# Top-k threshold search in the attention projection: counting for two query tiles moves to the Scalar engine, with inverted accept logic and a final one-ulp correction

A Trainium2 kernel in raw Bass, reviewed for correctness before it was run.

## The reference

~~~python
import jax, jax.numpy as jnp
from jax import lax
import numpy as np
D_MODEL = 1024
BATCH = 1
SEQ = 1024
DEPTH = 2
DEC_BATCH = 1
DEC_SEQ = 32
PAST_LEN = 512
CHUNK = 64
N_MIXERS = 2
N_ATT = (DEPTH + N_MIXERS - 1) // N_MIXERS
N_REC = DEPTH // N_MIXERS
EPS = 1e-6
N_HEADS = 8
ATT_WIDTH = D_MODEL
HEAD_DIM = ATT_WIDTH // N_HEADS
N_KV_HEADS = 2
GROUP = N_HEADS // N_KV_HEADS
KV_WIDTH = N_KV_HEADS * HEAD_DIM
IDX_HEADS = 8
IDX_DIM = 128
MAX_SELECT = 256
QBLK = 128
ROPE_THETA = 10000.0
ATT_SCALE = HEAD_DIM ** -0.5
IDX_SCALE = (IDX_HEADS * IDX_DIM) ** -0.5
ATT_IN = 2 * ATT_WIDTH + 2 * KV_WIDTH + IDX_HEADS * IDX_DIM + IDX_DIM + IDX_HEADS
REC_HEADS = 8
REC_DK = 128
REC_DV = D_MODEL // REC_HEADS
REC_KW = REC_HEADS * REC_DK
REC_WIDTH = REC_HEADS * REC_DV
REC_IN = 2 * REC_KW + 2 * REC_WIDTH
kernel_name = 'dsa_hgrn2_streaming_step'
def split_cols(p, sizes):
    out = []
    off = 0
    for s in sizes:
        out.append(p[..., off:off + s])
        off += s
    return out
def rmsnorm(x, w):
    xf = x.astype(jnp.float32)
    y = xf * lax.rsqrt(jnp.mean(xf * xf, axis=-1, keepdims=True) + EPS)
    return (y * w.astype(jnp.float32)).astype(x.dtype)
def rope(x, pos):
    half = x.shape[-1] // 2
    inv = ROPE_THETA ** (-jnp.arange(half, dtype=jnp.float32) / half)
    ang = pos.astype(jnp.float32)[:, None] * inv[None, :]
    cos = jnp.cos(ang)[None, :, None, :]
    sin = jnp.sin(ang)[None, :, None, :]
    xf = x.astype(jnp.float32)
    x1, x2 = xf[..., :half], xf[..., half:]
    return jnp.concatenate([x1 * cos - x2 * sin, x2 * cos + x1 * sin], axis=-1).astype(x.dtype)
def attn_project(hn, w_in, pos):
    B, L, _ = hn.shape
    p = hn @ w_in
    q, k, v, z, qi, ki, wi = split_cols(p, [ATT_WIDTH, KV_WIDTH, KV_WIDTH, ATT_WIDTH, IDX_HEADS * IDX_DIM, IDX_DIM, IDX_HEADS])
    q = rope(q.reshape(B, L, N_HEADS, HEAD_DIM), pos)
    k = rope(k.reshape(B, L, N_KV_HEADS, HEAD_DIM), pos)
    v = v.reshape(B, L, N_KV_HEADS, HEAD_DIM)
    qi = rope(qi.reshape(B, L, IDX_HEADS, IDX_DIM), pos)
    ki = rope(ki.reshape(B, L, 1, IDX_DIM), pos)[:, :, 0]
    return q, k, v, z, qi, ki, wi
def dsa_attend(q, qi, wi, q_pos, k, v, ki, k_pos, n_sel):
    B, T = q.shape[:2]
    f32 = jnp.float32
    idx_logits = jnp.einsum('bthd,bsd->bths', qi.astype(f32), ki.astype(f32))
    score = jnp.einsum('bth,bths->bts', wi.astype(f32) * IDX_SCALE, jax.nn.relu(idx_logits))
    q_chunk = q_pos // CHUNK
    admissible = (k_pos[None, :] // CHUNK) <= q_chunk[:, None]
    score = jnp.where(admissible[None], score, -jnp.inf)
    _, sel = lax.top_k(score, n_sel)
    valid = (k_pos[sel] // CHUNK) <= q_chunk[None, :, None]
    take = jax.vmap(lambda rows, ids: rows[ids])
    k_sel = take(k, sel)
    v_sel = take(v, sel)
    qg = q.reshape(B, T, N_KV_HEADS, GROUP, HEAD_DIM)
    logits = jnp.einsum('btkgd,btskd->btkgs', qg, k_sel).astype(f32) * ATT_SCALE
    logits = jnp.where(valid[:, :, None, None, :], logits, -jnp.inf)
    probs = jax.nn.softmax(logits, axis=-1).astype(v.dtype)
    o = jnp.einsum('btkgs,btskd->btkgd', probs, v_sel)
    return o.reshape(B, T, N_HEADS, HEAD_DIM)
def attn_out(o, z, w_out):
    B, L = o.shape[:2]
    return (o.reshape(B, L, ATT_WIDTH) * jax.nn.silu(z)) @ w_out
def attn_prompt(hn, w_in, w_out):
    B, L, _ = hn.shape
    pos = jnp.arange(L, dtype=jnp.int32)
    q, k, v, z, qi, ki, wi = attn_project(hn, w_in, pos)
    n_sel = min(MAX_SELECT, L // 4)
    def block(b):
        start = b * QBLK
        sl = lambda a: lax.dynamic_slice_in_dim(a, start, QBLK, axis=1)
        qpos = start + jnp.arange(QBLK, dtype=jnp.int32)
        return dsa_attend(sl(q), sl(qi), sl(wi), qpos, k, v, ki, pos, n_sel)
    o = lax.map(block, jnp.arange(L // QBLK, dtype=jnp.int32))
    o = jnp.moveaxis(o, 0, 1).reshape(B, L, N_HEADS, HEAD_DIM)
    return attn_out(o, z, w_out), k, v, ki
def attn_sample(hn, w_in, w_out, ck, cv, cki):
    B, T, _ = hn.shape
    past = ck.shape[1]
    pos = past + jnp.arange(T, dtype=jnp.int32)
    q, k, v, z, qi, ki, wi = attn_project(hn, w_in, pos)
    k_all = jnp.concatenate([ck.astype(k.dtype), k], axis=1)
    v_all = jnp.concatenate([cv.astype(v.dtype), v], axis=1)
    ki_all = jnp.concatenate([cki.astype(ki.dtype), ki], axis=1)
    k_pos = jnp.arange(past + T, dtype=jnp.int32)
    n_sel = min(MAX_SELECT, (past + T) // 4)
    o = dsa_attend(q, qi, wi, pos, k_all, v_all, ki_all, k_pos, n_sel)
    return attn_out(o, z, w_out), k, v, ki
def rec_project(hn, w_in, lb):
    B, L, _ = hn.shape
    p = hn @ w_in
    q, fp, vi, z = split_cols(p, [REC_KW, REC_KW, REC_WIDTH, REC_WIDTH])
    f = lb + (1.0 - lb) * jax.nn.sigmoid(fp.astype(jnp.float32))
    q = jax.nn.silu(q.astype(jnp.float32)).reshape(B, L, REC_HEADS, REC_DK)
    g = jnp.log(f).reshape(B, L, REC_HEADS, REC_DK)
    k = (1.0 - f).reshape(B, L, REC_HEADS, REC_DK)
    v = vi.astype(jnp.float32).reshape(B, L, REC_HEADS, REC_DV)
    return q, k, v, g, z
def rec_chunk(S0, q, k, v, g):
    C = q.shape[1]
    b = jnp.cumsum(g, axis=1)
    causal = jnp.tril(jnp.ones((C, C), dtype=bool))
    diff = jnp.minimum(b[:, :, None] - b[:, None, :], 0.0)
    decay = jnp.where(causal[None, :, :, None, None], jnp.exp(diff), 0.0)
    scores = jnp.einsum('bthk,bshk,btshk->bhts', q, k, decay)
    o = jnp.einsum('bhts,bshv->bthv', scores, v) + jnp.einsum('bthk,bhkv->bthv', q * jnp.exp(b), S0)
    b_last = b[:, -1]
    S = jnp.exp(b_last)[..., None] * S0 + jnp.einsum('bshk,bshv->bhkv', k * jnp.exp(b_last[:, None] - b), v)
    return o, S
def rec_out(o, z, gnorm, w_out, dtype):
    B, L = o.shape[:2]
    o = o * lax.rsqrt(jnp.mean(o * o, axis=-1, keepdims=True) + EPS) * gnorm.astype(jnp.float32)
    o = o.reshape(B, L, REC_WIDTH) * jax.nn.silu(z.astype(jnp.float32))
    return o.astype(dtype) @ w_out
def rec_prompt(hn, w_in, w_out, gnorm, lb):
    B, L, _ = hn.shape
    q, k, v, g, z = rec_project(hn, w_in, lb)
    S0 = jnp.zeros((B, REC_HEADS, REC_DK, REC_DV), jnp.float32)
    n = L // CHUNK
    to_chunks = lambda a: jnp.moveaxis(a.reshape((B, n, CHUNK) + a.shape[2:]), 1, 0)
    def step(S, xs):
        o, S = rec_chunk(S, *xs)
        return S, o
    S, o = lax.scan(step, S0, (to_chunks(q), to_chunks(k), to_chunks(v), to_chunks(g)))
    o = jnp.moveaxis(o, 0, 1).reshape(B, L, REC_HEADS, REC_DV)
    return rec_out(o, z, gnorm, w_out, hn.dtype), S.astype(hn.dtype)
def rec_sample(hn, w_in, w_out, gnorm, lb, S0):
    q, k, v, g, z = rec_project(hn, w_in, lb)
    o, S = rec_chunk(S0.astype(jnp.float32), q, k, v, g)
    return rec_out(o, z, gnorm, w_out, hn.dtype), S.astype(S0.dtype)
def setup_inputs(seed: int = 0) -> dict:
    key = jax.random.key(seed)
    ks = jax.random.split(key, 14)
    nrm = lambda kk, shape, scale: jax.random.normal(kk, shape, jnp.float32) * scale
    return {
        'x_prompt': nrm(ks[0], (BATCH, SEQ, D_MODEL), 1.0),
        'x_sample': nrm(ks[1], (DEC_BATCH, DEC_SEQ, D_MODEL), 1.0),
        'cache_k': nrm(ks[2], (N_ATT, DEC_BATCH, PAST_LEN, N_KV_HEADS, HEAD_DIM), 1.0),
        'cache_v': nrm(ks[3], (N_ATT, DEC_BATCH, PAST_LEN, N_KV_HEADS, HEAD_DIM), 1.0),
        'cache_kidx': nrm(ks[4], (N_ATT, DEC_BATCH, PAST_LEN, IDX_DIM), 1.0),
        'state_rec': nrm(ks[5], (N_REC, DEC_BATCH, REC_HEADS, REC_DK, REC_DV), 0.3),
        'norm_w': 1.0 + nrm(ks[6], (DEPTH, D_MODEL), 0.02),
        'final_norm_w': 1.0 + nrm(ks[7], (D_MODEL,), 0.02),
        'att_w_in': nrm(ks[8], (N_ATT, D_MODEL, ATT_IN), D_MODEL ** -0.5),
        'att_w_out': nrm(ks[9], (N_ATT, ATT_WIDTH, D_MODEL), ATT_WIDTH ** -0.5),
        'rec_w_in': nrm(ks[10], (N_REC, D_MODEL, REC_IN), D_MODEL ** -0.5),
        'rec_w_out': nrm(ks[11], (N_REC, REC_WIDTH, D_MODEL), REC_WIDTH ** -0.5),
        'rec_gnorm_w': 1.0 + nrm(ks[12], (N_REC, REC_HEADS, REC_DV), 0.02),
        'rec_lb_logits': nrm(ks[13], (N_REC, REC_KW), 0.5),
    }
def reference(x_prompt, x_sample, cache_k, cache_v, cache_kidx, state_rec, norm_w, final_norm_w,
              att_w_in, att_w_out, rec_w_in, rec_w_out, rec_gnorm_w, rec_lb_logits):
    p_lb = jax.nn.softmax(rec_lb_logits.astype(jnp.float32), axis=0)
    lb = jnp.cumsum(p_lb, axis=0) - p_lb[0]
    h = x_prompt
    kp, vp, kip, sp = [], [], [], []
    for i in range(DEPTH):
        j = i // N_MIXERS
        hn = rmsnorm(h, norm_w[i])
        if i % N_MIXERS == 0:
            out, k, v, ki = attn_prompt(hn, att_w_in[j], att_w_out[j])
            kp.append(k)
            vp.append(v)
            kip.append(ki)
        else:
            out, s = rec_prompt(hn, rec_w_in[j], rec_w_out[j], rec_gnorm_w[j], lb[j])
            sp.append(s)
        h = h + out
    y_prompt = rmsnorm(h, final_norm_w)
    h = x_sample
    ks_, vs_, kis_, ss_ = [], [], [], []
    for i in range(DEPTH):
        j = i // N_MIXERS
        hn = rmsnorm(h, norm_w[i])
        if i % N_MIXERS == 0:
            out, k, v, ki = attn_sample(hn, att_w_in[j], att_w_out[j], cache_k[j], cache_v[j], cache_kidx[j])
            ks_.append(k)
            vs_.append(v)
            kis_.append(ki)
        else:
            out, s = rec_sample(hn, rec_w_in[j], rec_w_out[j], rec_gnorm_w[j], lb[j], state_rec[j])
            ss_.append(s)
        h = h + out
    y_sample = rmsnorm(h, final_norm_w)
    k_prompt = jnp.stack(kp)
    v_prompt = jnp.stack(vp)
    kidx_prompt = jnp.stack(kip)
    state_rec_prompt = jnp.stack(sp)
    k_sample = jnp.stack(ks_)
    v_sample = jnp.stack(vs_)
    kidx_sample = jnp.stack(kis_)
    state_rec_sample = jnp.stack(ss_)
    return (y_prompt, y_sample, k_prompt, v_prompt, kidx_prompt, state_rec_prompt,
            k_sample, v_sample, kidx_sample, state_rec_sample)
_drawn_inputs = setup_inputs
def setup_inputs(seed=0):
    import zlib
    import numpy as np
    out = dict(_drawn_inputs(seed))
    spreads = {}
    factors = {'state_rec': 7.621, 'final_norm_w': 2.863, 'rec_gnorm_w': 5.538}
    for name, (base, spread) in spreads.items():
        noise = np.random.default_rng([zlib.crc32(name.encode()), seed]).standard_normal(out[name].shape)
        drawn = base * np.exp(spread * noise) if base else spread * noise
        out[name] = __import__('jax').numpy.asarray(drawn.astype(out[name].dtype))
    for name, factor in factors.items():
        out[name] = (out[name] * factor).astype(out[name].dtype)
    return out
~~~

## The kernel before

This version passed the check below.

Parts that the change does not touch are left out, as marked.

~~~python
from contextlib import ExitStack
import numpy as np
import concourse.bass as bass
from concourse import mybir
ALU = mybir.AluOpType
ACT = mybir.ActivationFunctionType
AX = mybir.AxisListType
F32 = mybir.dt.float32
F32R = mybir.dt.float32r
BF16 = mybir.dt.bfloat16
U32 = mybir.dt.uint32
U8 = mybir.dt.uint8
P = 128
D = 1024
KT = D // P
SEQ, DEC, PAST = 1024, 32, 512
T = SEQ + DEC
NT = (T + P - 1) // P
SAMPLE = NT - 1
CW = T // 3
EPS = 1e-6
HEADS, KVH, GROUP, HD = 8, 2, 4, 128
IH = 8
ATT_SCALE = HD ** -0.5
IDX_SCALE = (IH * 128) ** -0.5
SEL_PROMPT, SEL_SAMPLE = 256, (PAST + DEC) // 4
BLK = 64
KEYS_S = PAST + DEC
FAR = -3.0e38
OFF = 1.0e30
Q0, K0, V0, Z0, QI0, KI0, WI0 = 0, 1024, 1280, 1536, 2560, 3584, 3712
WI_TILE = WI0 + IH - P
W_SLOTS = 3
TILES = [KI0, WI_TILE] + [QI0 + P * i for i in range(IH)] + [K0 + P * i for i in range(2 * KVH)]
for _i in range(HEADS):
    TILES += [Z0 + P * _i, Q0 + P * _i]
RH, DK, DV = 8, 128, 128
REC_Q, REC_F, REC_V, REC_Z = range(4)
REC_TILES = [(_part, _head) for _head in range(RH) for _part in (REC_F, REC_Q, REC_V, REC_Z)]
REC_SLOTS = 3
LEVELS = 6
G_FLOOR = 1.0e-19
def rows(t):
    return DEC if t == SAMPLE else P
def span(t):
    return slice(t * P, t * P + rows(t))
def keys(t):
    return KEYS_S if t == SAMPLE else P * (t + 1)
class Space:
# ... lines 50 to 56 left out
BIG = KT * T * 4
def build(nc, io):
    with ExitStack() as ctx:
        def sem(name):
            return ctx.enter_context(nc.semaphore(name))
        ps = [ctx.enter_context(nc.psum_tensor(f"bank{i}", [P, 512], F32)) for i in range(4)]
        wide = ctx.enter_context(nc.psum_tensor("wide", [P, 4, 512], F32))
# ... lines 64 to 70 left out
        S = dict(io=io, sem=sem, ps=ps, wide=wide, ident=ident, columns=columns, half=half, stats=stats,
# ... lines 72 to 84 left out
        S["q_dram"] = nc.dram_tensor("q_rotated", (HEADS, HD, T), F32, kind="Internal").ap()
        S["h_dram"] = nc.dram_tensor("residual", (T, D), F32, kind="Internal").ap()
        S["g_dram"] = nc.dram_tensor("gated", (RH, DV, T), F32, kind="Internal").ap()
# ... lines 88 to 123 left out
        final_out(nc, S)
def split_normed(dve, S, layer, bank, g, t, tr_ready, count, hi_done, lo_done, act_hi_done=None):
    r = rows(t)
    dve.wait_ge(tr_ready, count)
    x = bank.rearrange("p (k q) -> p k q", k=4)[:, :, 0:r]
    w = S["columns"][:, layer, 4 * g:4 * g + 4]
# ... lines 130 to 167 left out
def output_product(pe, S, g_parts, w_parts, t, n, u):
    return product(pe, S["ps"][u % 4][:], [lambda k, x=x: x[:, t % 2, k, :] for x in g_parts],
                   [lambda k, x=x: x[n][:, k, :] for x in w_parts])
def norm_stats_pool(pool, stats, half, t, squares_ready, count, pool_order, rstd_ready):
    r = rows(t)
    pool.wait_ge(squares_ready, count)
    pool.tensor_scalar(stats[0:r, 1, t:t + 1], stats[0:r, 0, t:t + 1], 1.0 / D, EPS, ALU.mult,
                       ALU.add).then_inc(pool_order, 1)
    pool.wait_ge(pool_order, t + 1)
    pool.tensor_tensor(stats[0:r, 2, t:t + 1], stats[0:r, 1, t:t + 1], half[0:r, :],
                       ALU.pow).then_inc(rstd_ready, 1)
def token_rows(io, t):
    if t == SAMPLE:
        return io["x_sample"][0]
    return io["x_prompt"][0, span(t), :]
def cached_keys(score):
    return score[:, 0:PAST // P * 384].rearrange("p (b c) -> p b c", b=PAST // P)
def input_norm(nc, S):
# ... lines 186 to 192 left out
    FIRST_WEIGHT = 3
# ... lines 194 to 199 left out
    with nc.Block() as block:
# ... lines 201 to 221 left out
        def _(act):
# ... lines 223 to 230 left out
            for t in range(NT):
# ... lines 232 to 235 left out
                act.activation(junk[0:r], xin[0:r, t % 3, :], ACT.Square,
                               accum_out=stats[0:r, 0, t:t + 1]).then_inc(squares_ready, 1)
                if t >= 2:
                    upper(t - 2)
# ... lines 240 to 252 left out
        def _(dve):
            def scale(t):
                r = rows(t)
                dve.wait_ge(rstd_ready, t + 1)
# ... lines 257 to 285 left out
def attention_project(nc, S, space):
# ... lines 287 to 298 left out
    for c, col in enumerate(tiles):
# ... lines 300 to 303 left out
        if col == WI_TILE:
            units += [("wi", c, part, None) for part in range(3)]
        elif col == V0:
            units += [("v", c, None, t) for t in range(NT)]
        elif col > V0 and col < Z0:
            continue
        elif Z0 <= col < QI0:
            units += [("gate", c, part, zT[:, (col - Z0) // P]) for part in range(3)]
        elif col < K0:
            units += [("q", c, part, col // P) for part in range(3)]
        else:
            target = kiT[:] if col == KI0 else qiT[:, (col - QI0) // P] if col >= QI0 else kT[:, (col - K0) // P]
            units += [("rope", c, part, target) for part in range(3)]
    N = len(units)
    dves = [u[0] == "rope" for u in units]
    n_act = list(range(N + 1))
    n_dve = [sum(dves[:i]) for i in range(N + 1)]
    n_rope = [sum(u[0] in ("rope", "q") for u in units[:i]) for i in range(N + 1)]
    n_q = [sum(u[0] == "q" for u in units[:i]) for i in range(N + 1)]
    n_score = [sum(u[0] == "score" for u in units[:i]) for i in range(N + 1)]
    last_wi = max(i for i, u in enumerate(units) if u[0] == "wi")
    first_score = next(i for i, u in enumerate(units) if u[0] == "score")
    last_of_tile = {u[1]: i for i, u in enumerate(units) if u[0] != "score"}
    second_v = tiles.index(V0) + 1
    last_of_tile[second_v] = last_of_tile[second_v - 1]
    assert (second_v - 1) % SLOTS + 1 == second_v % SLOTS
    after = {}
    for c in range(SLOTS, len(tiles)):
        after.setdefault(min(last_of_tile[c - SLOTS] + 2, last_of_tile[c - 1]), []).append(c)
    v_last = max(i for i, u in enumerate(units) if u[0] == "v")
    rows_before = {v_last + 4 + 3 * t: t for t in range(NT)}
    def rotated(i):
        kind, c, part, target = units[i]
        return relu[:, n_q[i] % 2, 0:CW] if kind == "q" else target[:, part * CW:(part + 1) * CW]
    const_in, cache_in, raw_in = S["tables_in"], S["cache_in"], S["raw_in"]
    cache_tr, cache_out = sem("cache_tr"), sem("cache_out")
    lo_done, wi_tr, wi_out = S["w_lo_done"], sem("wi_tr"), sem("wi_out")
    q_stored = [sem("q_stored0"), sem("q_stored1")]
    acc_ready = sem("acc_ready")
    act_read, dve_read = sem("act_read"), sem("dve_read")
    sin_done, cos_done, rope_done, ki_s_done = sem("sin_done"), sem("cos_done"), sem("rope_done"), sem("ki_s_done")
    scored, order = sem("scored"), sem("select_order")
    k_tr, k_out, stored, open_done = sem("k_tr"), sem("k_out"), [sem("stored0"), sem("stored1")], sem("open_done")
    v_stored = sem("v_stored")
    raw, w_hi, w_lo = S["w_raw"], S["w_hi"], S["w_lo"]
    w = (w_hi, w_lo)
    counts, limits, sel, bits, marks, ranks = (S[n] for n in ("counts", "limits", "sel", "bits", "marks", "ranks"))
    cos, sin = S["cos"], S["sin"]
    swapped = space("swapped", [P, 3, CW])
    relu = space("relu", [P, 2, 512])
    wi = space("wi", [P, NT, IH])
    kiTs = space("kiT_sample", [P, KEYS_S])
    NI = len(itiles)
    k_rows = ranks[:, 0:768].rearrange("p (s c) -> p s c", s=2)
    ck = cached_keys(score)
    wiT = score[0:DEC, 2048:2048 + T]
    with nc.Block() as block:
        @block.sync
        def _(sp):
            def load(c):
                if c >= SLOTS:
                    sp.wait_ge(acc_ready, last_of_tile[c - SLOTS] + 1)
                sp.dma_start(raw[:, c % SLOTS], w_in[:, :, tiles[c]:tiles[c] + P]).then_inc(raw_in[c % SLOTS], 16)
            def store_q(c, parts):
                for i, (kind, tile, part, head) in enumerate(units):
                    if kind == "q" and tile == c and part in parts:
                        sp.wait_ge(rope_done, n_rope[i + 1])
                        sp.dma_start(q_dram[head, :, part * CW:(part + 1) * CW],
                                     relu[:, n_q[i] % 2, 0:CW]).then_inc(q_stored[n_q[i] % 2], 16)
# ... lines 373 to 381 left out
            done = 0
            for c in range(SLOTS, len(tiles) + SLOTS):
                store_q(c - SLOTS, (0,))
                if c < len(tiles):
                    load(c)
                store_q(c - SLOTS, (1, 2))
# ... lines 388 to 401 left out
        def _(pe):
# ... lines 403 to 417 left out
            for i, (kind, c, part, target) in enumerate(units):
# ... lines 419 to 434 left out
                elif kind == "v":
                    last = product(pe, bank[:, 0:2 * P].rearrange("p (s c) -> p s c", s=2),
                                   [lambda k, x=x: x[:, k, token_block(target)[0]] for x in hn],
                                   [lambda k, x=x: x[:, c % SLOTS:c % SLOTS + 2, k, :] for x in w])
                else:
                    t, n = target, keys(target)
                    size = n if n <= 512 else n // 2
                    if i == first_score:
# ... lines 443 to 450 left out
                    last = pe.matmul(bank[0:rows(t), 0:size], qiT[:, c, span(t)],
                                     src[:, part * size:(part + 1) * size], start=True, stop=True)
                last.then_inc(acc_ready, 1)
        @block.scalar
        def _(act):
            def copy_cache():
                for j in range(3):
                    act.wait_ge(cache_tr, j + 1)
                    dst = kiTs[:, 0:PAST] if j == 2 else kTs[:, j, 0:PAST]
                    act.copy(dst, wide[:, j, :]).then_inc(cache_out, 1)
            def copy_rows(t):
                act.wait_ge(k_tr, t + 1)
                if t >= 2:
                    act.wait_ge(stored[t % 2], 32 * (t // 2))
                act.copy(k_rows[0:rows(t), t % 2, :], wide[0:rows(t), t % 2, 0:384]).then_inc(k_out, 1)
            for i, (kind, c, part, target) in enumerate(units):
                if i in rows_before:
                    copy_rows(rows_before[i])
                if i == 3:
                    copy_cache()
                act.wait_ge(acc_ready, i + 1)
                if kind in ("rope", "q"):
                    r = n_rope[i]
                    if r >= 3:
                        act.wait_ge(rope_done, r - 2)
                    act.copy(swapped[0:64, r % 3, :], ps[i % 4][64:128, 0:CW])
                    last = act.copy(swapped[64:128, r % 3, :], ps[i % 4][0:64, 0:CW])
                    if kind == "q":
                        if n_q[i] >= 2:
                            act.wait_ge(q_stored[n_q[i] % 2], 16 * (n_q[i] // 2))
                        last = act.copy(rotated(i), ps[i % 4][:, 0:CW])
                    last.then_inc(act_read, 1)
                elif kind == "wi":
                    act.mul(wiT[:, part * CW:(part + 1) * CW], ps[i % 4][P - DEC:P, 0:CW], IDX_SCALE).then_inc(act_read, 1)
                elif kind == "gate":
                    act.activation(target[:, part * CW:(part + 1) * CW], ps[i % 4][:, 0:CW],
                                   ACT.Silu).then_inc(act_read, 1)
                elif kind == "v":
                    act.copy(v[0:rows(target), target, :], ps[i % 4][token_block(target)[1], 0:256]).then_inc(act_read, 1)
                else:
                    s, r, n = n_score[i], rows(target), keys(target)
                    size = n if n <= 512 else n // 2
                    if s >= 2:
                        act.wait_ge(scored, s - 1)
                    act.activation(relu[0:r, s % 2, 0:size], ps[i % 4][0:r, 0:size], ACT.Relu).then_inc(act_read, 1)
                for c in after.get(i, []):
                    split_weights_hi(act, S, c)
        @block.gpsimd
        def _(pool):
            pool.memset(opened[:], 0.0).then_inc(open_done, 1)
            pool.wait_ge(open_done, 1)
            for t in range(2):
                end = (1, 3)[t] * P
                pool.memset(opened[0:BLK, end - BLK:end], -OFF).then_inc(open_done, 1)
            pending = []
            def add_sine():
                if pending:
                    i, r, dst = pending.pop()
                    if units[i][0] == "q":
                        pool.wait_ge(cos_done, n_q[i + 1])
                    else:
                        pool.wait_ge(dve_read, n_dve[i + 1])
                    pool.wait_ge(sin_done, r + 1)
                    pool.tensor_tensor(dst, dst, swapped[:, r % 3, :], ALU.add).then_inc(rope_done, 1)
            pool.wait_ge(const_in, 48)
            for i, (kind, c, part, target) in enumerate(units):
                if kind not in ("rope", "q"):
                    add_sine()
                    for c in after.get(i, []):
                        split_weights_lo(pool, S, c)
                    continue
# ... lines 522 to 530 left out
                if i == 2:
# ... lines 532 to 534 left out
                    pool.tensor_copy(kiTs[:, PAST:], kiT[:, SEQ:T]).then_inc(ki_s_done, 1)
                for c in after.get(i, []):
                    split_weights_lo(pool, S, c)
            add_sine()
        @block.vector
        def _(dve):
            n_order = 0
            def step(instruction):
                nonlocal n_order
                n_order += 1
                instruction.then_inc(order, 1)
            def link(instruction):
                step(instruction)
                dve.wait_ge(order, n_order)
            def tile(i, t):
                return score[0:rows(t), at[t]:at[t] + keys(t)]
            def close(t):
                if t != SAMPLE:
                    step(dve.memset(score[0:BLK, at[t] + keys(t) - BLK:at[t] + keys(t)], FAR))
            def flat(j):
                return sel[:, j, :]
            def begin():
                link(dve.memset(counts[:], 0.0))
                step(dve.memset(sel[:], 0.0))
                link(dve.memset(bits[:], 0))
                for t in itiles:
                    close(t)
                dve.wait_ge(order, n_order)
                for i, t in enumerate(itiles):
                    count(i, t, 0.0, ALU.is_ge, 0)
                dve.wait_ge(order, n_order)
                link(dve.tensor_tensor(flat(0), counts[:, 0:NI], limits[:, 0, :], ALU.is_ge))
                step(dve.tensor_scalar(flat(1), flat(0), 2.0, -1.0, ALU.mult, ALU.add))
                link(dve.tensor_tensor(flat(2), flat(0), limits[:, 2, :], ALU.mult))
                link(dve.tensor_tensor(flat(2), flat(2), limits[:, 1, :], ALU.add))
                turn()
            def turn():
                dve.wait_ge(order, n_order)
                for i, t in enumerate(itiles):
                    r = rows(t)
                    step(dve.tensor_scalar(tile(i, t), tile(i, t), sel[0:r, 1, i:i + 1], None, ALU.mult))
                dve.wait_ge(order, n_order)
                for t in itiles:
                    close(t)
                dve.wait_ge(order, n_order)
            def count(i, t, bound, op, first):
                r = rows(t)
                dve.wait_ge(order, n_order - (i > 0))
                step(dve.tensor_scalar(marks[0:r, i % 2, 0:keys(t)], tile(i, t), bound, 0.0, op, ALU.add,
                                       accum_out=counts[0:r, first + i:first + i + 1]))
            def search(bit):
                def propose():
                    link(dve.tensor_scalar(bits[:, 1, :], bits[:, 0, :], 1 << bit, None, ALU.bitwise_or))
                def decide():
                    dve.wait_ge(order, n_order)
                    link(dve.tensor_tensor(bits[:, 2, :], counts[:, 0:NI], flat(2), ALU.is_ge))
                    link(dve.copy_predicated(bits[:, 0, :], bits[:, 2, :], bits[:, 1, :]))
                return [(0, propose)] + [
                    (keys(t), lambda i=i, t=t: count(i, t, bits[0:rows(t), 1, i:i + 1].bitcast(F32), ALU.is_ge, 0))
                    for i, t in enumerate(itiles)] + [(300, decide)]
            dve.wait_ge(const_in, 48)
            work = [(4 * KEYS_S, begin)] + [step for bit in range(30, -1, -1) for step in search(bit)]
            begun, slack = False, 0
            for i, (kind, c, part, target) in enumerate(units):
                if kind == "rope":
                    dve.wait_ge(act_read, n_act[i + 1])
                    dst = rotated(i)
                    dve.tensor_tensor(dst, ps[i % 4][:, 0:CW], cos[:, part * CW:(part + 1) * CW],
                                      ALU.mult).then_inc(dve_read, 1)
                elif kind == "score":
                    s, r, n, h = n_score[i], rows(target), keys(target), c
                    size = n if n <= 512 else n // 2
                    dst = score[0:r, at[target] + part * size:at[target] + (part + 1) * size]
                    if s == 0:
                        dve.wait_ge(wi_tr, 1)
                        src = wide[:, 3, 0:NT * DEC].rearrange("p (t h) -> p t h", h=DEC)[:, :, DEC - IH:]
                        dve.tensor_copy(wi[:, 0:SAMPLE], src[:, 0:SAMPLE]).then_inc(wi_out, 1)
                        dve.tensor_copy(wi[0:DEC, SAMPLE], src[0:DEC, SAMPLE]).then_inc(wi_out, 1)
                        dve.wait_ge(wi_out, 2)
                        dve.wait_ge(cache_tr, 3)
                    dve.wait_ge(act_read, n_act[i + 1])
                    if h == 0:
                        dve.tensor_scalar(dst, relu[0:r, s % 2, 0:size], wi[0:r, target, h:h + 1], None,
                                          ALU.mult).then_inc(scored, 1)
                    else:
                        dve.wait_ge(scored, s)
                        dve.scalar_tensor_tensor(dst, relu[0:r, s % 2, 0:size], wi[0:r, target, h:h + 1], dst,
                                                 ALU.mult, ALU.add).then_inc(scored, 1)
                if kind != "score" and n_score[i] > 0:
                    if not begun:
                        begun = True
                        dve.wait_ge(scored, n_score[i])
                    if kind == "rope":
                        slack += 2650
                        while work[0][0] <= slack:
                            length, run = work.pop(0)
                            slack -= length
                            run()
            for length, run in work:
                run()
def attention(nc, S):
    sem, ps, wide, pT, q_dram = S["sem"], S["ps"], S["wide"], S["pT"], S["q_dram"]
    gT, kT, v, ident = S["gT"], S["kT"], S["v"], S["ident"]
    kTs, cv, score, opened = S["kTs"], S["cv"], S["score"], S["open"]
    items = [(t, h) for t in range(NT) for h in range(HEADS)]
    N, LAG, RING = len(items), 4, 5
    masks, off = {0: opened[:, 0:P], 1: opened[:, P:3 * P]}, 0
    for t in range(2, NT):
        masks[t] = score[0:rows(t), off:off + keys(t)]
        off += keys(t)
    def banks(i):
        n = (keys(items[i][0]) + P - 1) // P
        return [(a, min(4, n - a)) for a in range(0, n, 4)]
    first_bank = [sum(len(banks(j)) for j in range(i)) for i in range(N + 1)]
    def key_rows(t, j):
        return DEC if t == SAMPLE and j == PAST // P else P
    keys_done = sem("sample_keys_done")
    logits_ready, logits_read, exp_done = sem("logits_ready"), sem("logits_read"), sem("exp_done")
    inv_done, probs_ready, pT_ready, pT_out = sem("inv_done"), sem("probs_ready"), sem("pT_ready"), sem("pT_out")
    mixed, gated, order = sem("mixed"), sem("gated"), sem("mark_order")
    counts, limits, sel, bits, marks, ranks = (S[n] for n in ("counts", "limits", "sel", "bits", "marks", "ranks"))
    logits = wide[:].rearrange("p (s b) c -> p s (b c)", s=2)
    q_in, wo_in = [sem("q_in0"), sem("q_in1")], sem("wo_in")
# ... lines 658 to 662 left out
    with nc.Block() as block:
# ... lines 664 to 680 left out
        def _(pe):
# ... lines 682 to 708 left out
            def mix(g, quarter):
                t, h = items[4 * g]
                kv, r = h // GROUP, rows(t)
                if quarter == 0:
                    pe.wait_ge(pT_out, first_bank[4 * g + 4])
                    if g >= 2:
                        pe.wait_ge(gated, g - 1)
                n = (keys(t) + P - 1) // P
                for j in range((n * quarter + 3) // 4, (n * (quarter + 1) + 3) // 4):
                    kr = key_rows(t, j)
                    src = cv[:, j] if t == SAMPLE and j < PAST // P else v[0:kr, SAMPLE if t == SAMPLE else j]
                    last = pe.matmul(ps[2 + g % 2][:, 0:4 * r].rearrange("p (g q) -> p g q", g=4),
                                     src[:, kv * HD:(kv + 1) * HD], pT[0:kr, g % 2, j, :, 0:r],
# ... lines 722 to 729 left out
                if i >= LAG + 4:
                    mix((i - LAG - 4) // 4, (i - LAG) % 4)
        @block.vector
        def _(dve):
            n_order = 0
            def link(instruction):
                nonlocal n_order
                n_order += 1
                instruction.then_inc(order, 1)
                dve.wait_ge(order, n_order)
            def marking(t):
                i, r, n, x = t - 2, rows(t), keys(t), masks[t]
                sign, bound, left = (sel[0:r, j, i:i + 1] for j in (1, 3, 4))
                above, on, rank = marks[0:r, 0, 0:n], marks[0:r, 1, 0:n], ranks[0:r, 0:n]
                def start():
                    link(dve.tensor_tensor(bound, bits[0:r, 0, i:i + 1].bitcast(F32), sign, ALU.mult))
                    link(dve.tensor_scalar(x, x, sign, None, ALU.mult))
                    if t != SAMPLE:
                        link(dve.memset(x[0:BLK, n - BLK:n], FAR))
                return [
                    start,
                    lambda: link(dve.tensor_scalar(above, x, bound, 0.0, ALU.is_gt, ALU.add,
                                                   accum_out=counts[0:r, i:i + 1])),
                    lambda: link(dve.tensor_scalar(on, x, bound, None, ALU.is_equal)),
                    lambda: link(dve.tensor_tensor(left, limits[0:r, 0, i:i + 1], counts[0:r, i:i + 1], ALU.subtract)),
                    lambda: link(dve.tensor_tensor_scan(rank, on, on, 0.0, ALU.add, ALU.max)),
                    lambda: link(dve.scalar_tensor_tensor(rank, rank, left, on, ALU.is_le, ALU.mult)),
                    lambda: link(dve.scalar_tensor_tensor(rank, rank, 1.0, above, ALU.subtract, ALU.add)),
                    lambda: link(dve.tensor_scalar(x, rank, OFF, None, ALU.mult)),
                ]
            def shift(i):
                t, h = items[i]
                r, n = rows(t), keys(t)
                dve.wait_ge(logits_ready, i + 1)
                if i >= RING:
                    dve.wait_ge(pT_ready, first_bank[i - RING + 1])
                dve.tensor_tensor_reduce(out=probs[0:r, i % RING, 0:n], in0=logits[0:r, i % 2, 0:n],
                                         in1=masks[t], scale=-ATT_SCALE, scalar=3.0e38, op0=ALU.add,
                                         op1=ALU.min, accum_out=low[0:r, 0, i:i + 1]).then_inc(logits_read, 1)
            def divide(i):
                t, h = items[i]
                r, n = rows(t), keys(t)
                dve.wait_ge(exp_done, i + 1)
                dve.reciprocal(low[0:r, 2, i:i + 1], low[0:r, 1, i:i + 1]).then_inc(inv_done, 1)
# ... lines 774 to 795 left out
        def _(act):
            for i in range(N + LAG):
                if i < N:
# ... lines 799 to 801 left out
                    act.activation(probs[0:r, i % RING, 0:n], probs[0:r, i % RING, 0:n], ACT.Exp, scale=-1.0,
                                   bias=low[0:r, 0, i:i + 1], accum_out=low[0:r, 1, i:i + 1]).then_inc(exp_done, 1)
                if i >= LAG:
                    t, h = items[i - LAG]
# ... lines 806 to 817 left out
def attention_out(nc, S):
# ... lines 819 to 838 left out
    with nc.Block() as block:
# ... lines 840 to 879 left out
        def _(dve):
# ... lines 881 to 890 left out
            for t in range(NT):
# ... lines 892 to 898 left out
                for n in range(2):
# ... lines 900 to 905 left out
                    dve.tensor_tensor(h[0:r, t % 2, n * 512:(n + 1) * 512], product_rows,
                                      xin[0:r, t % 2, n * 512:(n + 1) * 512], ALU.add).then_inc(h_ready, 1)
                dve.wait_ge(h_ready, 2 * t + 2)
                dve.wait_ge(rstd_ready, t + 1)
# ... lines 910 to 917 left out
        def _(act):
# ... lines 919 to 925 left out
            for t in range(NT):
# ... lines 927 to 938 left out
                act.activation(junk[0:r], h[0:r, t % 2, :], ACT.Square,
                               accum_out=stats[0:r, 0, t:t + 1]).then_inc(squares_ready, 1)
            for c in range(REC_SLOTS):
                rec_weights_hi(act, S, c)
# ... lines 943 to 960 left out
def recurrence(nc, S):
    io, sem, ps, wide, hn = S["io"], S["sem"], S["ps"], S["wide"], (S["hn_hi"], S["hn_lo"])
    g_dram, ident, columns, half = S["g_dram"], S["ident"], S["columns"], S["half"]
    SLOTS = REC_SLOTS
    PER_HEAD = 12
    products, at = [], {}
    def plan(kind, head, g, level=None):
        at[kind, head, g, level] = len(products)
        products.append((kind, head, g, level))
# ... lines 970 to 1002 left out
    STORED = RH - 2
# ... lines 1004 to 1051 left out
    with nc.Block() as block:
# ... lines 1053 to 1069 left out
        def _(pe):
            def project(i):
# ... lines 1072 to 1078 left out
                last.then_inc(acc_ready, 1)
            def multiply(kind, head, g, level=None):
                i = at[kind, head, g, level]
                if i >= 4:
# ... lines 1083 to 1088 left out
                for j, c in enumerate(range(cs.start, cs.stop)):
# ... lines 1090 to 1099 left out
                    elif kind == "state":
                        if j == 0:
                            pe.wait_ge(act_read, n_act[max(at["k_T", head, g, None], at["v_T", head, g, None]) + 1])
                        last = pe.matmul(wide[:, i % 4, j * P:(j + 1) * P], kbT[0:r, c, :], v[0:r, slot, c, :],
                                         start=True, stop=True)
# ... lines 1105 to 1154 left out
        def _(act):
# ... lines 1156 to 1169 left out
            act.wait_ge(lb_done, 1)
            act.activation(bound[:, 1, :], bound[:, 0, :], ACT.Exp).then_inc(lb_exp, 1)
            def forget_gate(head):
                if head >= 2:
# ... lines 1174 to 1193 left out
            for p in range(RH):
# ... lines 1195 to 1202 left out
                if p:
                    act.wait_ge(product_ready, at["v_T", p - 1, 2, None] + 1)
                for j in range(6, 9):
                    read_projection(u + j)
# ... lines 1207 to 1211 left out
                if p >= 2:
                    act.wait_ge(dve_read, n_dve[at["out_T", p - 2, 2, None] + 1])
                for j in range(9, 12):
                    read_projection(u + j)
# ... lines 1216 to 1228 left out
        def _(pool):
# ... lines 1230 to 1232 left out
            def keep(head):
                pool.wait_ge(g_ready, head + 1)
                pool.tensor_scalar(k[:, head % 2, :], k[:, head % 2, :], -1.0, 1.0, ALU.mult, ALU.add).then_inc(k_ready, 1)
            def store_gated(head):
                pool.wait_ge(dve_read, n_dve[at["out_T", head, 2, None] + 1])
                pool.dma_start(g_dram[head], gT[:]).then_inc(g_stored, 16)
            keep(0)
            split(SLOTS)
            for head in range(RH):
                slot = head % 2
                if head >= 2:
                    pool.wait_ge(product_ready, at["out", head - 2, 2, None] + 1)
                    pool.wait_ge(dve_read, states_done(head - 2))
                pool.dma_start(s0[:, slot, :], io["state_rec"][0, 0, head]).then_inc(s0_in[slot], 16)
# ... lines 1247 to 1272 left out
                for c in range(2):
                    cs, r = ((slice(0, SAMPLE), P), (slice(SAMPLE, NT), DEC))[c]
                    pool.wait_ge(act_read, n_act[at["out", head, 1 + c, None] + 1])
                    pool.tensor_tensor(squares[0:r, cs], o[0:r, cs], o[0:r, cs], ALU.mult).then_inc(squares_done, 1)
                pool.wait_ge(sums_done, 2 * head + 2)
                pool.tensor_scalar(sums[:, 1, :], sums[:, 0, :], 1.0 / DV, EPS, ALU.mult, ALU.add).then_inc(mean_done, 1)
                pool.wait_ge(mean_done, head + 1)
                pool.tensor_tensor(sums[:, 2, :], sums[:, 1, :], half[:].to_broadcast([P, NT]),
# ... lines 1281 to 1288 left out
        def _(dve):
            n_order = 0
            def link(instruction):
                nonlocal n_order
                n_order += 1
                instruction.then_inc(order, 1)
                dve.wait_ge(order, n_order)
            x = columns[:, 2, :]
            dve.tensor_tensor(bound[:, 0, :], x, x, ALU.subtract).then_inc(lb_done, 1)
            link(dve.memset(reset[:], 1.0))
            link(dve.memset(reset[:, 0:T:P], 0.0))
# ... lines 1300 to 1307 left out
            def gate_out(head):
                if head >= STORED:
                    dve.wait_ge(acc_ready, RH * PER_HEAD)
                for g in range(3):
                    i = at["out_T", head, g, None]
                    tokens, cs, r = group(g)
                    if g == 0 and head:
                        dve.wait_ge(g_stored, 16 * min(head, STORED))
                    dve.wait_ge(product_ready, i + 1)
                    dve.scalar_tensor_tensor(gT[:, tokens] if head < STORED else S["gT"][:, head, tokens],
                                             wide[:, i % 4, 0:(cs.stop - cs.start) * r], columns[:, 3, head:head + 1],
                                             zT[:, head % 2, tokens], ALU.mult, ALU.mult).then_inc(dve_read, 1)
            def differences(head):
                if head:
                    dve.wait_ge(product_ready, at["out", head - 1, 2, None] + 1)
                dve.wait_ge(log_done, head + 1)
                link(dve.tensor_scalar(logs[:], logs[:], 0.0, None, ALU.min))
                dve.tensor_tensor_scan(b[:, 0:T], reset[:], logs[:], 0.0, ALU.mult, ALU.add).then_inc(diff_ready, 1)
                dve.wait_ge(diff_ready, 9 * head + 1)
                bc = b[:, 0:SEQ].rearrange("p (c x) -> p c x", x=P)
# ... lines 1328 to 1359 left out
            def forget(head):
                dve.wait_ge(acc_read, head * PER_HEAD + 3)
                dve.tensor_scalar(k[:, head % 2, :], k[:, head % 2, :], bound[:, 5, head:head + 1], bound[:, 4, head:head + 1], ALU.mult,
                                  ALU.add).then_inc(f_ready, 1)
                dve.wait_ge(f_ready, head + 1)
                dve.tensor_scalar(logs[:], k[:, head % 2, :], G_FLOOR, 1.0, ALU.max, ALU.min).then_inc(g_ready, 1)
            def carry(head):
                slot = head % 2
# ... lines 1368 to 1390 left out
            def select_pairs(head):
# ... lines 1392 to 1400 left out
                for level in range(LEVELS):
                    for g in pair_groups(level):
# ... lines 1403 to 1411 left out
                        dve.wait_ge(dve_read, n_dve[before[g] + 1])
                        dve.copy_predicated(dst, mask.unsqueeze(1).to_broadcast([r, n, blocks, m]), part).then_inc(dve_read, 1)
                        before[g] = i
            sets = ((slice(0, SAMPLE), P), (slice(SAMPLE, NT), DEC))
            def norm_sums(head):
                for c, (cs, r) in enumerate(sets):
                    dve.wait_ge(squares_done, 2 * head + c + 1)
                    dve.tensor_reduce(sums[0:r, 0, cs], squares[0:r, cs], AX.X, ALU.add).then_inc(sums_done, 1)
            def norm(head):
                dve.wait_ge(rstd_done, head + 1)
# ... lines 1422 to 1441 left out
def final_out(nc, S):
# ... lines 1443 to 1457 left out
    with nc.Block() as block:
# ... lines 1459 to 1482 left out
        def _(dve):
# ... lines 1484 to 1488 left out
            for t in range(NT):
# ... lines 1490 to 1493 left out
                for n in range(2):
# ... lines 1495 to 1500 left out
                    half_row = h[0:r, t % 2, n * 512:(n + 1) * 512]
                    dve.tensor_tensor(half_row, product_rows, half_row, ALU.add).then_inc(h_ready, 1)
                dve.wait_ge(h_ready, 2 * t + 2)
                dve.wait_ge(rstd_ready, t + 1)
# ... lines 1505 to 1511 left out
        def _(act):
# ... lines 1513 to 1517 left out
            for t in range(NT):
# ... lines 1519 to 1529 left out
                act.activation(junk[0:r], h[0:r, t % 2, :], ACT.Square,
                               accum_out=stats[0:r, 0, t:t + 1]).then_inc(squares_ready, 1)
        @block.gpsimd
        def _(pool):
# ... lines 1534 to 1537 left out
INPUTS = ["x_prompt", "x_sample", "cache_k", "cache_v", "cache_kidx", "state_rec", "norm_w", "final_norm_w",
          "att_w_in", "att_w_out", "rec_w_in", "rec_w_out", "rec_gnorm_w", "rec_lb_logits"]
OUTPUTS = [("y_prompt", (1, SEQ, D)), ("y_sample", (1, DEC, D)), ("k_prompt", (1, 1, SEQ, KVH, HD)),
# ... lines 1541 to 1563 left out
def kernel(**inputs):
# ... lines 1565 to 1570 left out
    for name, a in given.items():
        arrays[f"in_{name}"] = a
        io[name] = nc.dram_tensor(f"in_{name}", a.shape, mybir.dt.from_np(a.dtype), kind="ExternalInput").ap()
    for name, shape in OUTPUTS:
        io[name] = nc.dram_tensor(f"out_{name}", shape, F32, kind="ExternalOutput").ap()
# ... lines 1576 to 1579 left out
~~~

## The change

The 31-step bitwise search for each query row's selection threshold ran wholly on the Vector engine. This version gives the counting for tiles 6 and 7 to the Scalar engine, which sums `Sign(bound - x)` in gaps after the last rope unit, while the Vector engine counts the other five tiles. The candidate bits alternate between two rows of `bits`, and a candidate is replaced by the old value where too many keys lie below it. Since a sign sum counts a key equal to the bound as half, a last pass tries the next float up for the two tiles.

~~~diff
--- before.py
+++ after.py
@@ -329,8 +329,15 @@
     assert (second_v - 1) % SLOTS + 1 == second_v % SLOTS
     after = {}
     for c in range(SLOTS, len(tiles)):
         after.setdefault(min(last_of_tile[c - SLOTS] + 2, last_of_tile[c - 1]), []).append(c)
+    BITS, PACE = 31, 6000
+    rope_last = max(i for i, u in enumerate(units) if u[0] == "rope")
+    counted_after, time = {}, 0
+    for i, u in enumerate(units):
+        if i > rope_last:
+            time += 2900 if u[0] == "v" else 3850
+            counted_after[i] = min(BITS, time // PACE)
     v_last = max(i for i, u in enumerate(units) if u[0] == "v")
     rows_before = {v_last + 4 + 3 * t: t for t in range(NT)}
     def rotated(i):
         kind, c, part, target = units[i]
@@ -342,8 +349,9 @@
     acc_ready = sem("acc_ready")
     act_read, dve_read = sem("act_read"), sem("dve_read")
     sin_done, cos_done, rope_done, ki_s_done = sem("sin_done"), sem("cos_done"), sem("rope_done"), sem("ki_s_done")
     scored, order = sem("scored"), sem("select_order")
+    proposed, act_counted = sem("proposed"), sem("act_counted")
     k_tr, k_out, stored, open_done = sem("k_tr"), sem("k_out"), [sem("stored0"), sem("stored1")], sem("open_done")
     v_stored = sem("v_stored")
     raw, w_hi, w_lo = S["w_raw"], S["w_hi"], S["w_lo"]
     w = (w_hi, w_lo)
@@ -353,8 +361,10 @@
     relu = space("relu", [P, 2, 512])
     wi = space("wi", [P, NT, IH])
     kiTs = space("kiT_sample", [P, KEYS_S])
     NI = len(itiles)
+    SIGNED = (itiles.index(6), itiles.index(7))
+    signs = space("signs", [P, D], BF16)
     k_rows = ranks[:, 0:768].rearrange("p (s c) -> p s c", s=2)
     ck = cached_keys(score)
     wiT = score[0:DEC, 2048:2048 + T]
     with nc.Block() as block:
@@ -462,8 +472,17 @@
                 act.wait_ge(k_tr, t + 1)
                 if t >= 2:
                     act.wait_ge(stored[t % 2], 32 * (t // 2))
                 act.copy(k_rows[0:rows(t), t % 2, :], wide[0:rows(t), t % 2, 0:384]).then_inc(k_out, 1)
+            def count_signs(step):
+                act.wait_ge(proposed, step + 1)
+                for i in SIGNED:
+                    t = itiles[i]
+                    act.activation(signs[0:rows(t), 0:keys(t)], score[0:rows(t), at[t]:at[t] + keys(t)], ACT.Sign,
+                                   bias=bits[0:rows(t), (step + 1) % 2, i:i + 1].bitcast(F32), scale=-1.0,
+                                   accum_out=counts[0:rows(t), i:i + 1]).then_inc(act_counted, 1)
+                    act.wait_ge(act_counted, len(SIGNED) * step + SIGNED.index(i) + 1)
+            counted = 0
             for i, (kind, c, part, target) in enumerate(units):
                 if i in rows_before:
                     copy_rows(rows_before[i])
                 if i == 3:
@@ -494,8 +513,14 @@
                         act.wait_ge(scored, s - 1)
                     act.activation(relu[0:r, s % 2, 0:size], ps[i % 4][0:r, 0:size], ACT.Relu).then_inc(act_read, 1)
                 for c in after.get(i, []):
                     split_weights_hi(act, S, c)
+                while counted < counted_after.get(i, 0):
+                    count_signs(counted)
+                    counted += 1
+            while counted < BITS:
+                count_signs(counted)
+                counted += 1
         @block.gpsimd
         def _(pool):
             pool.memset(opened[:], 0.0).then_inc(open_done, 1)
             pool.wait_ge(open_done, 1)
@@ -553,24 +578,26 @@
                     step(dve.memset(score[0:BLK, at[t] + keys(t) - BLK:at[t] + keys(t)], FAR))
             def flat(j):
                 return sel[:, j, :]
             def begin():
-                link(dve.memset(counts[:], 0.0))
+                link(dve.memset(counts[:, NI:2 * NI], 0.0))
+                link(dve.memset(counts[:, 0:NI], 2.0 * KEYS_S * P))
                 step(dve.memset(sel[:], 0.0))
                 link(dve.memset(bits[:], 0))
                 for t in itiles:
                     close(t)
                 dve.wait_ge(order, n_order)
                 for i, t in enumerate(itiles):
-                    count(i, t, 0.0, ALU.is_ge, 0)
+                    count(i, t, 0.0, ALU.is_ge, NI)
                 dve.wait_ge(order, n_order)
-                link(dve.tensor_tensor(flat(0), counts[:, 0:NI], limits[:, 0, :], ALU.is_ge))
+            def turn():
+                link(dve.tensor_tensor(flat(0), counts[:, NI:2 * NI], limits[:, 0, :], ALU.is_ge))
                 step(dve.tensor_scalar(flat(1), flat(0), 2.0, -1.0, ALU.mult, ALU.add))
                 link(dve.tensor_tensor(flat(2), flat(0), limits[:, 2, :], ALU.mult))
                 link(dve.tensor_tensor(flat(2), flat(2), limits[:, 1, :], ALU.add))
-                turn()
-            def turn():
-                dve.wait_ge(order, n_order)
+                for i, t in enumerate(itiles):
+                    step(dve.tensor_scalar(sel[:, 3, i:i + 1], flat(2)[:, i:i + 1], -2.0 if i in SIGNED else -1.0,
+                                           keys(t) + 1.0, ALU.mult, ALU.add))
                 for i, t in enumerate(itiles):
                     r = rows(t)
                     step(dve.tensor_scalar(tile(i, t), tile(i, t), sel[0:r, 1, i:i + 1], None, ALU.mult))
                 dve.wait_ge(order, n_order)
@@ -581,21 +608,42 @@
                 r = rows(t)
                 dve.wait_ge(order, n_order - (i > 0))
                 step(dve.tensor_scalar(marks[0:r, i % 2, 0:keys(t)], tile(i, t), bound, 0.0, op, ALU.add,
                                        accum_out=counts[0:r, first + i:first + i + 1]))
-            def search(bit):
+            def search(n):
+                old, new = bits[:, n % 2, :], bits[:, (n + 1) % 2, :]
                 def propose():
-                    link(dve.tensor_scalar(bits[:, 1, :], bits[:, 0, :], 1 << bit, None, ALU.bitwise_or))
+                    dve.tensor_scalar(new, old, 1 << (BITS - 1 - n), None, ALU.bitwise_or).then_inc(proposed, 1)
+                    dve.wait_ge(proposed, n + 1)
                 def decide():
                     dve.wait_ge(order, n_order)
-                    link(dve.tensor_tensor(bits[:, 2, :], counts[:, 0:NI], flat(2), ALU.is_ge))
-                    link(dve.copy_predicated(bits[:, 0, :], bits[:, 2, :], bits[:, 1, :]))
-                return [(0, propose)] + [
-                    (keys(t), lambda i=i, t=t: count(i, t, bits[0:rows(t), 1, i:i + 1].bitcast(F32), ALU.is_ge, 0))
-                    for i, t in enumerate(itiles)] + [(300, decide)]
+                    dve.wait_ge(act_counted, len(SIGNED) * (n + 1))
+                    link(dve.tensor_tensor(bits[:, 2, :], counts[:, 0:NI], flat(3), ALU.is_ge))
+                    link(dve.copy_predicated(new, bits[:, 2, :], old))
+                propose()
+                for i, t in enumerate(itiles):
+                    if i not in SIGNED:
+                        count(i, t, bits[0:rows(t), (n + 1) % 2, i:i + 1].bitcast(F32), ALU.is_lt, 0)
+                decide()
+            def next_float():
+                found, up = bits[:, BITS % 2, :], bits[:, (BITS + 1) % 2, :]
+                link(dve.tensor_scalar(up, found, 0x7F800000, None, ALU.bitwise_and))
+                link(dve.tensor_scalar(up.bitcast(F32), up.bitcast(F32), 2.0 ** -23, None, ALU.mult))
+                link(dve.tensor_tensor(up.bitcast(F32), found.bitcast(F32), up.bitcast(F32), ALU.add))
+                link(dve.memset(counts[:, 0:NI], 0.0))
+                for i in SIGNED:
+                    t = itiles[i]
+                    count(i, t, bits[0:rows(t), (BITS + 1) % 2, i:i + 1].bitcast(F32), ALU.is_ge, 0)
+                dve.wait_ge(order, n_order)
+                link(dve.tensor_tensor(bits[:, 2, :], counts[:, 0:NI], flat(2), ALU.is_ge))
+                for i in range(NI):
+                    if i not in SIGNED:
+                        step(dve.memset(bits[:, 2, i:i + 1], 0))
+                dve.wait_ge(order, n_order)
+                link(dve.copy_predicated(found, bits[:, 2, :], up))
             dve.wait_ge(const_in, 48)
-            work = [(4 * KEYS_S, begin)] + [step for bit in range(30, -1, -1) for step in search(bit)]
-            begun, slack = False, 0
+            work = [begin, turn]
+            begun = False
             for i, (kind, c, part, target) in enumerate(units):
                 if kind == "rope":
                     dve.wait_ge(act_read, n_act[i + 1])
                     dst = rotated(i)
@@ -623,16 +671,13 @@
                 if kind != "score" and n_score[i] > 0:
                     if not begun:
                         begun = True
                         dve.wait_ge(scored, n_score[i])
-                    if kind == "rope":
-                        slack += 2650
-                        while work[0][0] <= slack:
-                            length, run = work.pop(0)
-                            slack -= length
-                            run()
-            for length, run in work:
-                run()
+                    if kind == "rope" and work:
+                        work.pop(0)()
+            for n in range(BITS):
+                search(n)
+            next_float()
 def attention(nc, S):
     sem, ps, wide, pT, q_dram = S["sem"], S["ps"], S["wide"], S["pT"], S["q_dram"]
     gT, kT, v, ident = S["gT"], S["kT"], S["v"], S["ident"]
     kTs, cv, score, opened = S["kTs"], S["cv"], S["score"], S["open"]
@@ -741,9 +786,9 @@
                 i, r, n, x = t - 2, rows(t), keys(t), masks[t]
                 sign, bound, left = (sel[0:r, j, i:i + 1] for j in (1, 3, 4))
                 above, on, rank = marks[0:r, 0, 0:n], marks[0:r, 1, 0:n], ranks[0:r, 0:n]
                 def start():
-                    link(dve.tensor_tensor(bound, bits[0:r, 0, i:i + 1].bitcast(F32), sign, ALU.mult))
+                    link(dve.tensor_tensor(bound, bits[0:r, 1, i:i + 1].bitcast(F32), sign, ALU.mult))
                     link(dve.tensor_scalar(x, x, sign, None, ALU.mult))
                     if t != SAMPLE:
                         link(dve.memset(x[0:BLK, n - BLK:n], FAR))
                 return [
~~~

## The check

The check is the build for the chip, then a run in the instruction-level simulator with its race detector on. The run must end, and the outputs must be finite and agree with the reference within bounds. The ways it can end:

A. it passes
B. a data race: two accesses to the same memory (SBUF, PSUM or DRAM) that nothing orders, a PSUM bank conflict among them
C. a semaphore race: a wait that different increments can meet, or an increment or clear that is not ordered with a wait and can change what the wait sees
D. deadlock or hang: instructions wait on each other for ever, whether the build finds the cycle, the simulator stops, or the run times out
E. NaN or inf turns up in an output or on the way
F. wrong values: finite, but they differ from the reference by more than the check allows
G. a read of memory that was never written or still holds another tile's data, or an access out of bounds
H. the build refuses the kernel: no space, an operand or instruction that the hardware rules do not allow, or a check of the builder such as low-precision accumulation
I. the chip stops the program with an error

## The review, before the run

**Accept rule, Vector tiles.** `counts` holds L = #(x < new), and `flat(3)` is n − K + 1 with K = `flat(2)`. L ≥ n − K + 1 means #(x ≥ new) ≤ K − 1, so the candidate is dropped. FAR columns fall in L and are part of `keys(t)`, so n is right for the closed rows too.

**Accept rule, Sign tiles.** The sum is L − G = n − 2G − E, and the reject bound is n − 2K + 1, so the candidate is kept iff 2G + E ≥ 2K.
- Below the K-th largest value, G ≥ K and it is kept.
- Above it, 2G + E ≤ 2K − 2 and it is dropped.
- At equality either may happen, so the search ends on x_K or one ulp below.

`next_float` tries `up` and takes it iff #(x ≥ up) ≥ K, which gives x_K in both cases. Exponent × 2^-23 is the right ulp, also when the step crosses a power of two. For x_K = 0, `found` and `up` are both 0. Tie ranking in `marking` therefore sees the same bound as before.

**Sign arithmetic.** `scale=-1.0` with a bias pointer gives bias − x. The Trainium skill's ScalarE page describes the affine as one fused multiply-add with one rounding, so the sign is exact. FAR gives about 3e38 plus a small bound, which is finite. Sums of ±1 over at most 1024 keys are exact in the fp32 `counts`; the BF16 `signs` is scrap.

**Ping-pong of `bits`.** Step n reads row n % 2 and writes row (n+1) % 2. ACT reads `(step + 1) % 2`, the same row. After 31 steps the result is in row 1, where `next_float` writes and `marking` now reads.

**ACT against DVE.**
- `turn` ends with `dve.wait_ge(order, n_order)` before the first `propose`, so `score` is settled when ACT passes `act.wait_ge(proposed, step + 1)`.
- ACT writes `counts` columns 4 and 5; DVE writes 0–3 and 6.
- `decide` waits `order` and `act_counted` at 2(n + 1), before it reads `counts` or overwrites the proposed row.
- ACT's next write needs `proposed` n + 2, which follows the linked `copy_predicated`.
- ACT waits its own `act_counted` after each activation, so reuse of `signs` is ordered.
- Each new semaphore has one incrementing engine: 31 and 62 increments, matching the last waits.

**Deadlock.** After the last rope, DVE has no unit work, so its proposals need only ACT's previous counts. The schedule covers 9·2900 + 48·3850 = 210900, which reaches 31 steps at `PACE` 6000; a tail loop takes any remainder. `begin` and `turn` need two rope units after the scores, and the second K tile gives three.

**Scratch reuse.** With i = 4 and 5 skipped, `marks` slots run 0, 1, 0, 1, 0, so `n_order - (i > 0)` still leaves only the other slot in flight. In `next_float`, i = 4 and 5 use different slots.

**Uninitialised data.** `counts[:, 0:NI]` starts at 139264, so uncounted sample rows 32–127 always reject and stay at 0. `sel[:, 3]` exists, since `marking` already uses index 4. ACT's `accum_out` must overwrite the column; existing `stats` and `low` uses show no seeding.

**Least trusted.** Three things rest on lines not shown: `counts` must have 2·NI = 14 columns, `Space` must accept a dtype, and it must have 2 KiB per partition left. The old explicit `counts[:, 0:NI]` and the `first` argument suggest a wider tensor. The immediate 0x7F800000 is below 2^31 and exact in fp32. A sign model that flushes denormals could spoil a row whose threshold is exactly zero.

Chances: A 83, B 2, C 1, D 2, E 1, F 5, G 1, H 5, I 0.

Forecast: A

## The result

The version passed the check. It also gave the right result on a Trainium2 chip.

## An earlier try

An earlier version of this change produced NaN or inf:

~~~text
NonfiniteError: bits_80 has 96 nonfinite elements, 10.714285714285714%
~~~

From that version to this one:

~~~diff
--- before.py
+++ after.py
@@ -573,19 +573,20 @@
                 dve.wait_ge(order, n_order)
             def tile(i, t):
                 return score[0:rows(t), at[t]:at[t] + keys(t)]
             def close(t):
                 if t != SAMPLE:
                     step(dve.memset(score[0:BLK, at[t] + keys(t) - BLK:at[t] + keys(t)], FAR))
             def flat(j):
                 return sel[:, j, :]
             def begin():
-                link(dve.memset(counts[:], 0.0))
+                link(dve.memset(counts[:, NI:2 * NI], 0.0))
+                link(dve.memset(counts[:, 0:NI], 2.0 * KEYS_S * P))
                 step(dve.memset(sel[:], 0.0))
                 link(dve.memset(bits[:], 0))
                 for t in itiles:
                     close(t)
                 dve.wait_ge(order, n_order)
                 for i, t in enumerate(itiles):
                     count(i, t, 0.0, ALU.is_ge, NI)
                 dve.wait_ge(order, n_order)
             def turn():
~~~

## Which parts matter

Each of these was run through the same check:

- the change without its part at lines 466 to 498 (from `for i, (kind, c, part, target) in enumerate(units):`) of the kernel before: deadlocked ("DeadlockException: Deadlock detected! / simulate(): machine quiescent with 8 timeline(s) still parked — deadlock: /   core 0 I-4976: parked on SemWait { wait: SyncWait { sync_type: semaphore, id: 145, ant_name: Some("act_counted"), wait_mode: sem_ge_imm, wait_value: Some(2), wait_reg: None }, receive_overhead_ns: 7 }")

## Why

**Initial value of `counts` under the reversed test.** The old rule accepted a candidate when `counts >= flat(2)`, so a count of zero meant "reject". The new rule puts the old value back when `counts >= flat(3)`, where `flat(3)` is n − K + 1 for the tiles counted on the Vector engine. A count of zero now means "accept".

Tile `SAMPLE` has 32 rows, so `count` never writes rows 32–127 of its column, yet `propose` and `decide` run on all 128 rows. The earlier try cleared `counts[:]` to 0.0. Those rows then kept every bit, the pattern passed through 0x7F800000 (inf), and it would end at 0x7FFFFFFF (NaN).

The message fits exactly: 96 elements are rows 32–127 of one column, and 96 of 128·7 = 896 is 10.714 %. The fix is `link(dve.memset(counts[:, 0:NI], 2.0 * KEYS_S * P))`, which is 139264 and far above any n − K + 1. The unused rows therefore reject every candidate and stay 0. The first total sits apart in `counts[:, NI:2 * NI]`, as it did in the earlier try, and those columns are still cleared to 0.0. Which instruction reported the value is not shown.

**Hand-off between Vector and Scalar engines.**
- `propose` writes the new row and increments `proposed`. `act.wait_ge(proposed, step + 1)` holds the Scalar engine until that row exists.
- `decide` waits `dve.wait_ge(act_counted, len(SIGNED) * (n + 1))` before it reads `counts` or changes the row.
- The Scalar engine cannot start its next step until the next `propose`, which comes after the linked `copy_predicated`.

The run without the Scalar engine's counting code shows that the second wait binds. The Vector engine parks on `act_counted` with wait value 2, the first `decide`. In code order the only holder would be `count_signs(0)`, which that run lacks. This is a missing producer, not a cycle.

**No cycle in the full version.** `counted_after` places counts only after `rope_last`, when the Vector engine has no unit work left. `begin` and `turn` are taken at two of the six K rope units, so the first `propose` needs no later Scalar work. The Scalar budget is 9·2900 + 48·3850 = 210900, which gives min(31, 35) = 31 steps. `while counted < BITS` would supply any remainder.

**Ping-pong rows.** Step n reads row n % 2 and writes row (n + 1) % 2. After 31 steps the answer is in row 1, `next_float` corrects row 1, and `marking` now reads `bits[0:r, 1, i:i + 1]`. If `marking` still read row 0, it would take `up` instead (not run).

**Half counts at equality.** The sign sum is n − 2G − E, and `flat(3)` for tiles 6 and 7 is n − 2K + 1. A candidate is kept iff 2G + E ≥ 2K. A candidate equal to the threshold may be dropped, so the search ends on it or one float below. `next_float` counts `is_ge` on the next float and accepts it only if K keys remain. Leaving this pass out was not run.

**Not settled.** A threshold with a zero exponent field gets a step of 0 in `next_float`, and nothing shows whether such a row occurs. The runs also do not show whether each wait inside `count_signs` is needed on its own.

## On a chip

A simulator pass leaves open whether ACT.Sign on the chip gives exact signs of `bound - x`, including zero at equality. The Trainium skill's ScalarE page warns that a function missing from the active table set writes wrong results without a fault, though a compiler pass normally prevents it. The chip run gave the right result, which answers this only for the inputs it used.

## The review in hindsight

The forecast of A was right. The deciding step was "`counts[:, 0:NI]` starts at 139264, so uncounted sample rows 32–127 always reject and stay at 0." That is the one place in which the earlier, failing try differed, and the review named the rows affected.

The hand-off analysis was right too. The review had `decide` wait for `act_counted` at 2(n + 1), and the run without the Scalar counts stops at 2.

One statement is too broad: "Exponent × 2^-23 is the right ulp". It holds for ordinary normal values. When the exponent field is zero the product is 0, and for very small normal values the step is subnormal. The review covered exact zero only. Nothing shown says whether a run reached such a threshold. The doubts about room for `signs` and the width of `counts` were closed by the pass.

## What to carry to other kernels

When an accept test is turned into a reject test, work out again what the initial value means for every lane that no instruction counts. Zero rejected under the old comparison and accepted under the new one, and 96 unused rows ran up to non-finite bit patterns. When counting moves to another engine, match each wait with the code that raises its semaphore: with the Scalar counting left out, the first wait for 2 was never met.
